# Two feed-forward, attention and convolution layers, then a two-branch attention block

A Trainium2 kernel in Tile, and a series of changes to it. Each change is traced through the code, then its result is given.

The kernel runs 256 tokens of width 1024 through two layers of feed-forward, mixer (attention heads plus a short convolution) and feed-forward, and then through `block2`. The projection weights come in units of 128 by 1024: `unit` has SP load each one into a `wr` tile, and `split` writes a rounded high part (`wh`, Activation) and the remainder (`wl`, DVE), from which `mm3` forms each product as three matmuls. `build` traces the program twice; the first trace records the order of units, and the second uses that plan to split `ahead` units ahead of use and to load `ahead_load` units ahead of the split. Attention heads are generators that `Weave` advances between projections, and `contract` accumulates the output products in four PSUM banks while `residual` adds them to `x` and queues the next transposes in `todo`. Tile adds the semaphores from tracked accesses; the queues named in `MAN` keep code order, and each tag has a fixed number of slots.

## The inputs

The reference program's inputs, by name, type and shape:

~~~text
x: float32 [1, 256, 1024]
ffn1_norm: float32 [2, 1024]
ffn1_wg: float32 [2, 1024, 2816]
ffn1_wu: float32 [2, 1024, 2816]
ffn1_wd: float32 [2, 2816, 1024]
mix_norm: float32 [2, 1024]
w_in: float32 [2, 1024, 2304]
conv_w: float32 [2, 3, 512]
attn_sink: float32 [2, 8]
w_out: float32 [2, 1024, 1024]
ffn2_norm: float32 [2, 1024]
ffn2_wg: float32 [2, 1024, 2816]
ffn2_wu: float32 [2, 1024, 2816]
ffn2_wd: float32 [2, 2816, 1024]
final_norm: float32 [1024]
meta_tokens_2: float32 [16, 1024]
norm_w_2: float32 [1, 1024]
w_in_2: float32 [1, 1024, 5696]
q_lat_norm_w_2: float32 [1, 256]
kv_lat_norm_w_2: float32 [1, 256]
w_uq_2: float32 [1, 256, 1536]
w_ukv_2: float32 [1, 256, 2048]
mla_qn_w_2: float32 [1, 128]
mla_qpe_w_2: float32 [1, 64]
mla_kn_w_2: float32 [1, 128]
mla_kpe_w_2: float32 [1, 64]
na_q_norm_w_2: float32 [1, 64]
na_k_norm_w_2: float32 [1, 64]
na_rel_bias_2: float32 [1, 16, 15, 31]
na_meta_bias_2: float32 [1, 16, 16]
w_out_2: float32 [1, 2048, 1024]
~~~

## The kernel

This version passes the check below. Parts that the changes do not touch are left out, as marked.

~~~python
import math
from contextlib import ExitStack
import numpy as np
import concourse.bass as bass
import concourse.bacc as bacc
import concourse.tile as tile
from concourse import mybir
from concourse.bass_utils import run_bass_kernel_spmd
from concourse.masks import make_identity
F32 = mybir.dt.float32
F32R = mybir.dt.float32r
U32 = mybir.dt.uint32
AF = mybir.ActivationFunctionType
ALU = mybir.AluOpType
AX = mybir.AxisListType
PSUM = bass.MemoryType.PSUM
DRAM = bass.MemoryType.DRAM
ENG = mybir.EngineType
P = 128
D = 1024
T = 256
NM = 16
TK = T + NM
KT = D // P
DFF = 2816
NG = DFF // 256
NF = DFF // P
DEPTH = 2
NH = 8
EPS = 1e-6
BIG = 1.0e30
NAH = 16
DRN = 7
WARM = 28
AHEAD, AHEAD_LOAD = 2, 4
G_F1, G_MX, G_F2 = 0, 16, 32
G_FIN, G_N2, G_CONV, G_LAT, G_HEAD = 48, 56, 64, 88, 92
G_ALL = 102
class Weave:
    def __init__(self, most=6):
        self.active, self.queue, self.most = [], [], most
    def add(self, gens):
        self.queue += gens
    def tick(self, start=1):
        for g in list(self.active):
            if next(g, self) is self:
                self.active.remove(g)
        while start and self.queue and len(self.active) < self.most:
            g = self.queue.pop(0)
            next(g)
            self.active.append(g)
            start -= 1
    def drain(self):
        while self.active or self.queue:
            self.tick()
class Ref:
    def __init__(self, name, idx=()):
        self.name, self.idx = name, idx
    def __getitem__(self, i):
        return Ref(self.name, self.idx + (i if isinstance(i, tuple) else (i,)))
class Kernel:
    def __init__(self, nc, tc, ctx, a, plan=None):
        self.plan, self.asked = plan, []
        self.at = self.n_load = self.n_split = 0
        self.ahead, self.ahead_load = AHEAD, AHEAD_LOAD
        self.pre = {}
        self.raws, self.units = [], []
        self.nc, self.tc, self.ctx, self.a = nc, tc, ctx, a
        pool = lambda name, **kw: ctx.enter_context(tc.tile_pool(name=name, **kw))
        self.cp = pool("cp", bufs=1)
        self.ring = pool("ring", bufs=1)
        self.xp = pool("xp", bufs=1)
        self.wp = pool("wp", bufs=1)
        self.sp = pool("sp", bufs=1)
        self.ps = pool("ps", bufs=1, space=PSUM)
        self.dp = pool("dp", bufs=1, space=DRAM)
        self.n = 0
        self.todo = []
    def nm(self, s):
        self.n += 1
        return f"{s}_{self.n}"
    def chunk(self, dt=F32, w=TK):
        return self.wp.tile([P, w], dt, tag="c", name=self.nm("c"), bufs=51)
    def small(self, w, tag="sm", p=P, bufs=24):
        return self.sp.tile([p, w], F32, tag=tag, name=self.nm(tag), bufs=bufs)
    def pp(self, dt=F32R):
        return self.wp.tile([P, 512], dt, tag="pp", name=self.nm("pp"), bufs=14)
    def ptile(self):
        return self.wp.tile([P, 384], F32, tag="p", name=self.nm("p"), bufs=6)
    def bank(self):
        return self.ps.tile([P, 512], F32, tag="ps", name=self.nm("ps"), bufs=8)
    def unit(self, src, pieces=1, mid=lambda: None):
        key = (src.name, src.idx)
        if self.plan is None:
            self.pre.pop(len(self.asked), lambda: None)()
            self.asked.append((key, pieces))
            raw, h, l = self.ring_tiles()
            self.load(raw, key, pieces)
            mid()
            self.split(raw, h, l)
            return h, l
        i = self.at
        self.at += 1
        assert self.plan[i][0] == key, (i, key, self.plan[i])
        n = len(self.plan)
        while self.n_load < min(i + 1 + self.ahead + self.ahead_load, n):
            self.pre.pop(self.n_load, lambda: None)()
            raw = self.ring.tile([P, 1024], F32, tag="wr", name=self.nm("wr"), bufs=5)
            self.load(raw, *self.plan[self.n_load])
            self.raws.append(raw)
            self.n_load += 1
        mid()
        while self.n_split < min(i + 1 + self.ahead, n):
            raw, pc = self.raws.pop(0), self.plan[self.n_split][1]
            h = self.ring.tile([P, 1024], F32R, tag="wh", name=self.nm("wh"), bufs=6)
            l = self.ring.tile([P, 1024], F32R, tag="wl", name=self.nm("wl"), bufs=6)
            w = 1024 // pc
            for j in range(pc):
                self.split(raw[:, j * w:(j + 1) * w], h[:, j * w:(j + 1) * w], l[:, j * w:(j + 1) * w])
            self.units.append((h, l))
            self.n_split += 1
        return self.units.pop(0)
    def load(self, raw, key, pieces):
        src = self.a[key[0]]
        for i in key[1]:
            src = src[i]
        w = 1024 // pieces
        for i in range(pieces):
            self.nc.sync.dma_start(out=raw[:, i * w:(i + 1) * w], in_=src[:, i * w:(i + 1) * w])
    def ring_tiles(self):
        return (self.ring.tile([P, 1024], F32, tag="wr", name=self.nm("wr"), bufs=5),
                self.ring.tile([P, 1024], F32R, tag="wh", name=self.nm("wh"), bufs=6),
                self.ring.tile([P, 1024], F32R, tag="wl", name=self.nm("wl"), bufs=6))
    def mm3(self, out, a, b, start, stop, skip=False):
        mm = self.nc.tensor.matmul
        kw = dict(skip_group_check=True) if skip else {}
        mm(out, lhsT=a[0], rhs=b[0], start=start, stop=False, **kw)
        mm(out, lhsT=a[0], rhs=b[1], start=False, stop=False, **kw)
        mm(out, lhsT=a[1], rhs=b[0], start=False, stop=stop, **kw)
    def split(self, src, h, l):
        self.nc.scalar.copy(h, src)
        self.nc.vector.tensor_tensor(out=l, in0=src, in1=h.bitcast(F32), op=ALU.subtract)
    def consts(self):
        nc, cp, a = self.nc, self.cp, self.a
        t = lambda w, name, p=P, dt=F32: cp.tile([p, w] if isinstance(w, int) else [p] + w, dt, name=name)
        self.ident = t(P, "ident")
        make_identity(nc, self.ident)
        self.ones = t(P, "ones")
        nc.vector.memset(self.ones, 1.0)
        self.mhalf = t(4, "mhalf")
        nc.vector.memset(self.mhalf, -0.5)
        nc.scalar.copy(t(4, "act0"), self.mhalf)
        self.gains = t(G_ALL, "gains")
        nc.sync.dma_start(out=self.gains, in_=a["gains"])
    def warm(self, n):
        ps = self.bank()
        for _ in range(n):
            self.nc.tensor.transpose(ps[:, :P], self.ones, self.ident)
    def load_x(self):
        nc = self.nc
        self.x = self.xp.tile([P, 2, D], F32, name="x")
        self.xt = [self.pp(F32) for _ in range(4)]
        def piece(q):
            self.pre[q] = lambda: nc.sync.dma_start(out=self.xt[q], in_=self.a["xT"][q])
        def rows(t):
            self.pre[4 + t] = lambda: nc.sync.dma_start(out=self.x[:, t, :], in_=self.a["x"][t])
        for q in range(4):
            piece(q)
        for t in range(2):
            rows(t)
        self.inv0 = [None, None]
    def xT_split(self, q):
        nc = self.nc
        for i in range(2):
            k = 2 * q + i
            g = self.gains[:, G_F1 + k:G_F1 + k + 1]
            src = self.xt[q][:, i * T:(i + 1) * T]
            nc.scalar.mul(self.xh[k][:, :T], src, g)
            nc.vector.scalar_tensor_tensor(out=self.xl[k][:, :T], in0=src, scalar=g, in1=self.xh[k][:, :T].bitcast(F32),
                                           op0=ALU.mult, op1=ALU.subtract)
    def late_consts(self):
        nc, cp, a = self.nc, self.cp, self.a
        t = lambda w, name, p=P, dt=F32: cp.tile([p, w] if isinstance(w, int) else [p] + w, dt, name=name)
        self.dist = t(384, "dist")
        nc.gpsimd.dma_start(out=self.dist, in_=a["dist"])
        self.sink = t(DEPTH * NH, "sink")
        nc.gpsimd.dma_start(out=self.sink, in_=a["sink"].partition_broadcast(P))
        self.sink8 = t(DEPTH * NH, "sink8")
        nc.vector.tensor_scalar(out=self.sink8, in0=self.sink, scalar1=8.0, scalar2=None, op0=ALU.mult)
        self.g2 = t(8, "g2")
        nc.vector.tensor_tensor(out=self.g2, in0=self.gains[:, G_FIN:G_FIN + 8], in1=self.gains[:, G_N2:G_N2 + 8], op=ALU.mult)
    def inv_tok(self, src, n, p=P):
        nc = self.nc
        s = self.small(2)
        for i in range(2):
            scr = self.pp(F32)
            nc.scalar.activation(scr[:p], src[:, i * 512:(i + 1) * 512], AF.Square, accum_out=s[:p, i:i + 1])
        nc.vector.tensor_tensor(out=s[:p, 0:1], in0=s[:p, 0:1], in1=s[:p, 1:2], op=ALU.add)
        return self.rs_tok(s[:, 0:1], n, p)
    def rs_tok(self, s, n, p=P):
        nc = self.nc
        m = self.small(1)
        nc.vector.tensor_scalar(out=m[:p], in0=s[:p], scalar1=1.0 / n, scalar2=EPS, op0=ALU.mult, op1=ALU.add)
        inv = self.small(1)
        nc.gpsimd.tensor_tensor(out=inv[:p], in0=m[:p], in1=self.mhalf[:p, :1], op=ALU.pow)
        return inv
    def new_xT(self):
        self.xh = [self.xp.tile([P, TK], F32R, tag=f"xh{k}", name=self.nm("xh")) for k in range(KT)]
        self.xl = [self.xp.tile([P, TK], F32R, tag=f"xl{k}", name=self.nm("xl")) for k in range(KT)]
    def xT_part(self, t, half, gain):
        nc = self.nc
        pss = [self.bank() for _ in range(2)]
        ks = [4 * half + i for i in range(4)]
        at = lambda i: pss[i // 2][:, (i % 2) * P:(i % 2 + 1) * P]
        cs = slice(t * P, (t + 1) * P)
        for i, k in enumerate(ks):
            nc.tensor.transpose(at(i), self.x[:, t, k * P:(k + 1) * P], self.ident)
        for i, k in enumerate(ks):
            nc.scalar.mul(self.xh[k][:, cs], at(i), gain[:, k:k + 1])
        for i, k in enumerate(ks):
            nc.vector.scalar_tensor_tensor(out=self.xl[k][:, cs], in0=at(i), scalar=gain[:, k:k + 1],
                                           in1=self.xh[k][:, cs].bitcast(F32), op0=ALU.mult, op1=ALU.subtract)
    def contract(self, items, finish, tail=4, mid=None):
        acc = {(t, half): self.bank() for half in range(2) for t in range(2)}
        n = len(items)
        got = {}
        def step(i, t, half):
            lh, w = got[i]
            self.mm3(acc[t, half], (lh[0][t], lh[1][t]),
                     (w[0][:, half * 512:half * 512 + 512], w[1][:, half * 512:half * 512 + 512]), i == 0, i == n - 1)
        for i in range(n - tail):
            got[i] = items[i]()
            for half in range(2):
                for t in range(2):
                    step(i, t, half)
            yield
        early = list(range(n - tail, n - tail // 2))
# ... lines 238 to 240 left out
        for i in early:
            for t in range(2):
                step(i, t, 0)
        if mid:
            mid()
        for i in early[:1]:
            for t in range(2):
                step(i, t, 1)
        for half in range(2):
            for t in range(2):
                for i in (early[1:] if half else []) + late:
                    if i not in got:
                        got[i] = items[i]()
                    step(i, t, half)
                    self.flush(3)
                finish(t, half, acc[t, half])
        yield
    def flush(self, age=0):
        while self.todo and self.todo[0][0] + 1 >= age:
            self.todo.pop(0)[1]()
        for e in self.todo:
            e[0] += 1
    def residual(self, scale, gain, last=False):
        nc = self.nc
        def finish(t, half, acc):
            xs = self.x[:, t, half * 512:half * 512 + 512]
            if scale == 1.0:
                nc.vector.tensor_tensor(out=xs, in0=acc, in1=xs, op=ALU.add)
            else:
                nc.vector.scalar_tensor_tensor(out=xs, in0=acc, scalar=scale, in1=xs, op0=ALU.mult, op1=ALU.add)
            if last:
                nc.sync.dma_start(out=self.a["out"][t, :, half * 512:half * 512 + 512], in_=xs)
                return
            if (t, half) == (0, 0):
                self.new_xT()
                self.inv = [None, None]
            self.todo.append([0, lambda: after(t, half)])
        def after(t, half):
            self.xT_part(t, half, gain)
            if half == 1:
                self.inv[t] = self.inv_tok(self.x[:, t, :], D)
        return finish
    def ffn(self, gu, wd, gain_next, extra=iter(()), first=False):
        nc = self.nc
        xh, xl = self.xh, self.xl
        hts, hs = {}, {}
        def act(j, banks):
            hs[j] = []
            inv = self.inv0
            for t in range(2):
                s = self.chunk()[:, :256]
                nc.scalar.activation(s, banks[t][:, :256], AF.Silu, scale=inv[t])
                h = self.chunk()[:, :256]
                nc.vector.scalar_tensor_tensor(out=h, in0=banks[t][:, 256:], scalar=inv[t], in1=s, op0=ALU.mult, op1=ALU.mult)
                hs[j].append(h)
        def mid(j):
            tb = self.bank()
            for t in range(2):
                for c in range(2):
                    nc.tensor.transpose(tb[:, c * 256 + t * P:c * 256 + (t + 1) * P], hs[j][t][:, c * P:(c + 1) * P], self.ident)
            hts[j] = self.pp(), self.pp()
            self.split(tb, *hts[j])
        def item(f):
            def get():
                w = self.unit(wd[f])
                o = (f % 2) * 256
                return tuple([x[:, o + t * P:o + (t + 1) * P] for t in range(2)] for x in hts[f // 2]), w
            return get
        down = None
        for j in range(NG):
            banks = [self.bank() for _ in range(2)]
            for q in range(4):
                if first and j == 0 and q == 0:
                    self.load_x()
                    self.ahead, self.ahead_load = 0, 2
                if first and j == 0:
                    u = self.unit(gu[j, q], 2 if q < 2 else 1, lambda: self.xT_split(q))
                else:
                    u = self.unit(gu[j, q])
                if first and j == 0 and q == 1:
                    self.ahead_load = AHEAD_LOAD
                if first and (j, q) in ((0, 3), (1, 0)):
                    self.inv0[j] = self.inv_tok(self.x[:, j, :], D)
                    self.ahead = j + 1
                for t in range(2):
                    for k in (2 * q, 2 * q + 1):
                        o = (k % 2) * 512
                        self.mm3(banks[t], (xh[k][:, t * P:(t + 1) * P], xl[k][:, t * P:(t + 1) * P]),
                                 (u[0][:, o:o + 512], u[1][:, o:o + 512]), k == 0, k == KT - 1)
                if j == 0 and q == 0 and not first:
                    self.flush()
                    self.inv0 = self.inv
                late = first and j == 1
                if late and q == 0:
                    act(0, prev)
                if q == (2 if late else 0) and j > 0:
                    mid(j - 1)
                for _ in range(2 * (q == 3) if late else (q in (1, 2) and 0 < j < NG - 1)):
                    if down is None:
                        down = self.contract([item(f) for f in range(NF)], self.residual(0.5, gain_next), mid=lambda: mid(NG - 1))
                    next(down)
            if first and j == 0:
                prev = banks
            else:
# ... lines 345 to 350 left out
    def bcast_inv(self, invs, width):
        nc = self.nc
        ps = self.bank()
        o = 0
        for inv, n in invs:
            dg = self.wp.tile([P, P], F32, tag="dg", name=self.nm("dg"), bufs=2)
            nc.vector.tensor_scalar(out=dg[:n, :n], in0=self.ident[:n, :n], scalar1=inv[:n], scalar2=None, op0=ALU.mult)
            nc.tensor.matmul(ps[:, o:o + n], lhsT=self.ones[:n, :], rhs=dg[:n, :n], start=True, stop=True)
            o += n
        return ps
    def proj_part(self, pr, ks):
        w, ps, n = pr
        for k in ks:
            self.mm3(ps[:, :n], (w[0][:, k * P:(k + 1) * P], w[1][:, k * P:(k + 1) * P]),
                     (self.xh[k][:, :n], self.xl[k][:, :n]), k == 0, k == KT - 1)
        return ps
    def proj(self, src, n):
        return self.proj_part((self.unit(src), self.bank(), n), range(KT))
    def proj_first(self, srcs):
        prs = [(self.unit(src), self.bank(), n) for src, n in srcs]
        for i, pr in enumerate(prs):
            self.proj_part(pr, range(4))
            if i == 1:
                self.flush()
        return [self.proj_part(pr, range(4, KT)) for pr in prs]
    def mixer(self, l, w_in, w_out, gain_next):
        nc = self.nc
        ib, ib2 = self.chunk()[:, :T], self.chunk()[:, :T]
        def scaled_split(ps):
            r = self.chunk()[:, :T]
            nc.vector.tensor_tensor(out=r, in0=ps[:, :T], in1=ib, op=ALU.mult)
            h, lo = self.chunk(F32R)[:, :T], self.chunk(F32R)[:, :T]
            self.split(r, h, lo)
            return h, lo
        cat, q, kv, wv = {}, {}, {}, Weave()
        def values(ps):
            vT = self.chunk()[:, :T]
            nc.vector.tensor_tensor(out=vT, in0=ps[:, :T], in1=ib, op=ALU.mult)
            kv["vT"] = vT
        def values2():
            pv = self.bank()
            for b in range(2):
                nc.tensor.transpose(pv[:, b * P:(b + 1) * P], kv["vT"][:, b * P:(b + 1) * P], self.ident)
            kv["v"] = self.chunk(F32R)[:, :T], self.chunk(F32R)[:, :T]
            self.split(pv[:, :T], *kv["v"])
        def soft(c, e):
            head = c + 4 * e
            r0 = 64 * e
            k = kv["k"]
            sl = -8.0 * 2.0 ** (-8.0 * (head + 1) / NH)
            ps = self.bank()
            for b in range(2):
                o, n = (0, P) if b == 0 else (P, 2 * P)
                self.mm3(ps[:, o:o + n], (q[c][0][r0:r0 + 64, b * P:(b + 1) * P], q[c][1][r0:r0 + 64, b * P:(b + 1) * P]),
                         (k[0][r0:r0 + 64, :n], k[1][r0:r0 + 64, :n]), True, True)
            p = self.ptile()
            nc.scalar.mul(p, self.dist, sl)
            m = self.small(2)
            i = l * NH + head
            for b, cs in ((0, slice(0, P)), (1, slice(P, 384))):
                nc.vector.tensor_tensor_reduce(out=p[:, cs], in0=ps[:, cs], in1=p[:, cs], scale=1.0, scalar=self.sink8[:, i:i + 1],
                                               op0=ALU.add, op1=ALU.max, accum_out=m[:, b:b + 1])
            nm = self.small(2)
            nc.vector.tensor_scalar(out=nm, in0=m, scalar1=-0.125, scalar2=None, op0=ALU.mult)
            su = self.small(2)
            nc.scalar.activation(p[:, :P], p[:, :P], AF.Exp, bias=nm[:, 0:1], scale=0.125, accum_out=su[:, 0:1])
            nc.scalar.activation(p[:, P:384], p[:, P:384], AF.Exp, bias=nm[:, 1:2], scale=0.125, accum_out=su[:, 1:2])
            yield
            den = self.small(2)
            nc.scalar.activation(den, nm, AF.Exp, bias=self.sink[:, i:i + 1])
            nc.vector.tensor_tensor(out=den, in0=den, in1=su, op=ALU.add)
            rd = self.small(2)
            nc.vector.reciprocal(rd, den)
            nc.vector.tensor_scalar(out=p[:, :P], in0=p[:, :P], scalar1=rd[:, 0:1], scalar2=None, op0=ALU.mult)
            nc.vector.tensor_scalar(out=p[:, P:384], in0=p[:, P:384], scalar1=rd[:, 1:2], scalar2=None, op0=ALU.mult)
            yield
            pt = self.bank()
            for i3 in range(3):
                nc.tensor.transpose(pt[:, i3 * P:(i3 + 1) * P], p[:, i3 * P:(i3 + 1) * P], self.ident)
            ph, pl = self.pp(), self.pp()
            self.split(pt[:, :384], ph[:, :384], pl[:, :384])
            yield
            yield
            vh, vl = kv["v"]
            po = self.bank()
            self.mm3(po[:, :T], (vh[:, :P], vl[:, :P]), (ph[:, :T], pl[:, :T]), True, False, skip=True)
            self.mm3(po[:, P:T], (vh[:, P:], vl[:, P:]), (ph[:, T:384], pl[:, T:384]), False, True, skip=True)
            if c not in cat:
                cat[c] = self.chunk(F32R)[:, :T], self.chunk(F32R)[:, :T]
            self.split(po[r0:r0 + 64, :T], cat[c][0][r0:r0 + 64], cat[c][1][r0:r0 + 64])
        def conv(c):
            g = G_CONV + 12 * l + c
            pc = self.proj(w_in[6 + 3 * c], T)
            cc = self.chunk()[:, :T]
            nc.vector.tensor_tensor(out=cc, in0=pc[:, :T], in1=ib2, op=ALU.mult)
            yield
            ph = self.proj(w_in[7 + 3 * c], T)
            u = self.chunk()
            nc.vector.memset(u[:, 0:2], 0.0)
            nc.vector.tensor_tensor(out=u[:, 2:2 + T], in0=ph[:, :T], in1=cc, op=ALU.mult)
            y = self.chunk()[:, :T]
            nc.scalar.mul(y, u[:, 2:2 + T], self.gains[:, g + 8:g + 9])
            nc.vector.scalar_tensor_tensor(out=y, in0=u[:, 1:1 + T], scalar=self.gains[:, g + 4:g + 5], in1=y, op0=ALU.mult, op1=ALU.add)
            nc.vector.scalar_tensor_tensor(out=y, in0=u[:, 0:T], scalar=self.gains[:, g:g + 1], in1=y, op0=ALU.mult, op1=ALU.add)
            nc.vector.tensor_tensor(out=y, in0=y, in1=ib, op=ALU.mult)
            yield
            pb = self.proj(w_in[8 + 3 * c], T)
            nc.vector.tensor_tensor(out=y, in0=pb[:, :T], in1=y, op=ALU.mult)
            cat[4 + c] = self.chunk(F32R)[:, :T], self.chunk(F32R)[:, :T]
            self.split(y, *cat[4 + c])
            yield
        def item(c):
            def get():
                w = self.unit(w_out[c])
                h, lo = cat[c]
                return ([h[:, t * P:(t + 1) * P] for t in range(2)], [lo[:, t * P:(t + 1) * P] for t in range(2)]), w
            return get
        p_k, p_q, p_v, p_q1 = self.proj_first([(w_in[c], T) for c in (0, 2, 1, 3)])
        inv = self.inv
        ps = self.bcast_inv([(inv[0], P), (inv[1], P)], T)
        nc.scalar.copy(ib, ps[:, :T])
        kv["k"] = scaled_split(p_k)
        q[0] = scaled_split(p_q)
        values(p_v)
        q[1] = scaled_split(p_q1)
        nc.scalar.activation(ib2, ps[:, :T], AF.Square)
        wv.add([soft(0, 0), soft(0, 1), soft(1, 0), soft(1, 1)])
        for c in (2, 3):
            q[c] = scaled_split(self.proj(w_in[2 + c], T))
            wv.add([soft(c, 0), soft(c, 1)])
            wv.tick()
        values2()
        for c in range(4):
            for _ in conv(c):
                wv.tick()
        out = self.contract([item(c) for c in (4, 5, 6, 7, 0, 1, 2, 3)], self.residual(1.0, gain_next))
        for _ in range(4):
            next(out)
            wv.tick()
        wv.drain()
        for _ in out:
            pass
    def rsqrt(self, m, p=P, w=TK):
        nc = self.nc
        y = self.chunk()[:p, :w]
        nc.scalar.activation(y, m, AF.Ln)
        nc.scalar.activation(y, y, AF.Exp, scale=-0.5)
        t = self.chunk()[:p, :w]
        nc.vector.tensor_tensor(out=t, in0=y, in1=y, op=ALU.mult)
        nc.vector.scalar_tensor_tensor(out=t, in0=t, scalar=-0.5, in1=m, op0=ALU.mult, op1=ALU.mult)
        nc.vector.scalar_tensor_tensor(out=y, in0=t, scalar=1.5, in1=y, op0=ALU.add, op1=ALU.mult)
        return y
    def block2_early(self):
        nc, cp, a, sp = self.nc, self.cp, self.a, self.sp
        t = lambda w, name, p=P, dt=F32: cp.tile([p, w] if isinstance(w, int) else [p] + w, dt, name=name)
        self.metaT = t([KT, NM], "metaT")
        nc.gpsimd.dma_start(out=self.metaT, in_=a["metaT"])
        meta = [self.pp(F32) for _ in range(2)]
        s = t(2, "ms")
        for i in range(2):
            nc.gpsimd.dma_start(out=meta[i][:NM], in_=a["meta"][:, i * 512:(i + 1) * 512])
            scr = self.pp(F32)
            nc.scalar.activation(scr[:NM], meta[i][:NM], AF.Square, accum_out=s[:NM, i:i + 1])
        nc.vector.tensor_tensor(out=s[:NM, 0:1], in0=s[:NM, 0:1], in1=s[:NM, 1:2], op=ALU.add)
        m = t(1, "mm")
        nc.vector.tensor_scalar(out=m[:NM], in0=s[:NM, 0:1], scalar1=1.0 / D, scalar2=EPS, op0=ALU.mult, op1=ALU.add)
        self.inv_meta = t(1, "minv")
        nc.gpsimd.tensor_tensor(out=self.inv_meta[:NM], in0=m[:NM], in1=self.mhalf[:NM, :1], op=ALU.pow)
        self.mbias = t(NAH * NM, "mbias")
        nc.gpsimd.dma_start(out=self.mbias, in_=a["meta_bias"].partition_broadcast(P))
    def block2_tables(self):
        self.block2_early()
        yield
        yield from self.block2_consts()
        yield from self.bias_tables()
    def bias_tables(self):
        nc, a = self.nc, self.a
        self.scratch = self.dp.tile([NAH, DRN, 64 * P], F32, name="scratch")
        mask = self.cp.tile([P, P], F32, name="namask")
        nc.gpsimd.dma_start(out=mask, in_=a["namask"])
        src = a["rel_bias"]
        flat = self.scratch.rearrange("(e h) r (q c) -> e q (h r) c", e=2, c=P)
        n = 8 * DRN
        for i in range(0, n, 4):
            tb = self.wp.tile([P, 2, TK], F32, tag="nb", name=self.nm("nb"), bufs=2).rearrange("p b c -> p (b c)")[:, :512]
            for e in range(2):
                sl = bass.AP(tensor=src.tensor, offset=src.offset + (e * n + i) * P, ap=[[0, 64], [1, 4 * P]])
                nc.gpsimd.dma_start(out=tb[64 * e:64 * e + 64], in_=sl)
            t3 = tb.rearrange("p (r c) -> p r c", c=P)
            nc.gpsimd.tensor_tensor(out=t3, in0=t3, in1=mask[:, None, :].to_broadcast([P, 4, P]), op=ALU.add)
            for e in range(2):
                nc.gpsimd.dma_start(out=flat[e][:, i:i + 4], in_=t3[64 * e:64 * e + 64])
            yield
    def block2_consts(self):
        nc, cp, a = self.nc, self.cp, self.a
        t = lambda w, name, p=P, dt=F32: cp.tile([p, w] if isinstance(w, int) else [p] + w, dt, name=name)
        self.cosT = self.chunk()
        nc.gpsimd.dma_start(out=self.cosT, in_=a["cosT"])
        self.sinT = self.chunk()
        nc.gpsimd.dma_start(out=self.sinT, in_=a["sinT"])
        self.perm = t(P, "perm")
        nc.gpsimd.dma_start(out=self.perm, in_=a["perm"])
        self.ind1 = t([8, 16], "ind1")
        nc.gpsimd.dma_start(out=self.ind1, in_=a["ind1"])
        self.ind2 = t([8, 16], "ind2")
        nc.gpsimd.dma_start(out=self.ind2, in_=a["ind2"])
        self.id16 = t(16, "id16", 16, F32R)
        nc.vector.tensor_copy(out=self.id16, in_=self.ident[:16, :16])
# ... lines 559 to 562 left out
        gh = G_HEAD
        self.gk = t(2, "gk")
        nc.vector.tensor_tensor(out=self.gk[:, 0:1], in0=g[:, gh:gh + 1], in1=g[:, gh + 2:gh + 3], op=ALU.mult)
        nc.vector.scalar_tensor_tensor(out=self.gk[:, 1:2], in0=g[:, gh + 6:gh + 7], scalar=0.125, in1=g[:, gh + 7:gh + 8], op0=ALU.mult, op1=ALU.mult)
        self.rope = {}
        for name, gi in (("q", 1), ("k", 3)):
            c = t(TK, "rope_cos_" + name)
            s = t(TK, "rope_sin_" + name)
            sw = gh + (8 if name == "q" else 9)
            nc.vector.tensor_scalar(out=c, in0=self.cosT, scalar1=g[:, gh + gi:gh + gi + 1], scalar2=None, op0=ALU.mult)
            nc.vector.tensor_scalar(out=s, in0=self.sinT, scalar1=g[:, sw:sw + 1], scalar2=None, op0=ALU.mult)
            self.rope[name] = (c, s)
            yield
    def block2(self, w2, wuq, wukv, wv, wo):
        nc = self.nc
        for k in range(KT):
            h, l = self.xh[k][:, T:TK], self.xl[k][:, T:TK]
            nw = self.gains[:, G_N2 + k:G_N2 + k + 1]
            nc.scalar.mul(h, self.metaT[:, k, :], nw)
            nc.vector.scalar_tensor_tensor(out=l, in0=self.metaT[:, k, :], scalar=nw, in1=h.bitcast(F32), op0=ALU.mult, op1=ALU.subtract)
        tb = self.cp.tile([P, TK], F32, name="totbc")
        et = self.cp.tile([P, TK], F32, name="epst")
        def totals():
            tot = []
            fg = [self.pp(F32) for _ in range(2)]
            for half in range(2):
                nc.gpsimd.dma_start(out=fg[half], in_=self.a["final_norm"][half * 512:half * 512 + 512].partition_broadcast(P))
            for t in range(2):
                for half in range(2):
# ... lines 592 to 597 left out
            return tot
        def raw(ps, n):
            r = self.chunk()[:, :n]
            nc.vector.tensor_tensor(out=r, in0=ps[:, :n], in1=tb[:, :n], op=ALU.mult)
            return r
        def copied(ps, n):
            r = self.chunk()[:, :n]
            nc.scalar.copy(r, ps[:, :n])
            return r
        def lat(pss, n):
            rs, sqs = [], []
            for c in range(2):
                r = copied(pss[c], n)
                s = self.chunk()[:, :n]
                nc.scalar.activation(s, pss[c][:, :n], AF.Square)
                rs.append(r)
                sqs.append(s)
            nc.vector.tensor_tensor(out=sqs[0], in0=sqs[0], in1=sqs[1], op=ALU.add)
            return rs, sqs[0]
# ... lines 617 to 631 left out
        def squared(r, n):
            s = self.chunk()
            nc.scalar.activation(s[:, :n], r, AF.Square)
            if n < TK:
                nc.vector.memset(s[:, n:TK], 1.0)
            return s
# ... lines 638 to 650 left out
            def spread(item):
                r, n, two, c, _ = item
                o = self.bank()
                lt = self.bt[:, c, :] if two else self.id16[:, c:c + 1].to_broadcast([16, P])
                nc.tensor.matmul(o[:, :n], lhsT=lt, rhs=h[:, :n], start=True, stop=False)
                nc.tensor.matmul(o[:, :n], lhsT=lt, rhs=l[:, :n], start=False, stop=True)
                return o[:, :n]
            return spread
        def halves(r):
            h, l = self.chunk(F32R)[:, :r.shape[1]], self.chunk(F32R)[:, :r.shape[1]]
            self.split(r, h, l)
            return h, l
        def normed(item, spread, gain=None):
            r = item[0]
            o = spread(item)
            if gain is None:
                nc.vector.tensor_tensor(out=r, in0=o, in1=r, op=ALU.mult)
            else:
                nc.vector.scalar_tensor_tensor(out=r, in0=r, scalar=gain, in1=o, op0=ALU.mult, op1=ALU.mult)
            return halves(r)
        def roped(item, spread, which):
            r, n = item[0], item[1]
            cs, sn = self.rope[which]
            ps = self.bank()
            nc.tensor.matmul(ps[:, :n], lhsT=self.perm, rhs=r, start=True, stop=True)
            t = self.chunk()[:, :n]
            nc.vector.tensor_tensor(out=t, in0=ps[:, :n], in1=sn[:, :n], op=ALU.mult)
            nc.vector.tensor_tensor(out=r, in0=r, in1=cs[:, :n], op=ALU.mult)
            nc.vector.tensor_tensor(out=r, in0=r, in1=t, op=ALU.add)
            o = spread(item)
            nc.vector.tensor_tensor(out=r, in0=o, in1=r, op=ALU.mult)
            return halves(r)
        kts = ((0, P), (P, P), (T, NM))
        kpe = []
        def mla_up(g):
            def up(u, j, x, n):
                ps = self.bank()
                for k in range(2):
                    o = j * 256 + k * P
                    self.mm3(ps[:, :n], (u[0][:, o:o + P], u[1][:, o:o + P]), x[k], k == 0, k == 1)
                r = copied(ps, n)
                return r, n, squared(ps[:, :n], n)
# ... lines 693 to 735 left out
            wv_.active.append(ready())
        def probs(src, dst, sc, mx, act):
            nm = self.small(1)
            nc.vector.tensor_scalar(out=nm, in0=mx, scalar1=-sc, scalar2=None, op0=ALU.mult)
            su = self.small(1)
            nc.scalar.activation(dst, src, AF.Exp, bias=nm, scale=sc, accum_out=su)
            rd = self.small(1)
            nc.vector.reciprocal(rd, su)
            if act:
                nc.scalar.mul(dst, dst, rd)
            else:
                nc.vector.tensor_scalar(out=dst, in0=dst, scalar1=rd, scalar2=None, op0=ALU.mult)
        def transposed(ps2):
            pa, pb = self.bank(), self.bank()
            for b in range(2):
                for i, (o, n) in enumerate(kts):
                    dst = pa[:, i * T + b * P:i * T + b * P + P] if i < 2 else pb[:NM, b * P:(b + 1) * P]
                    nc.tensor.transpose(dst, ps2[b][:, o:o + n], self.ident)
            h, l = self.pp(), self.pp()
            self.split(pa, h, l)
            h2, l2 = self.chunk(F32R)[:NM, :T], self.chunk(F32R)[:NM, :T]
            self.split(pb[:NM, :T], h2, l2)
            return [(h[:, :T], l[:, :T]), (h[:, T:], l[:, T:]), (h2, l2)]
        def pv(pts, v):
            po = self.bank()
            for i in range(3):
                self.mm3(po[:, :T], v[i], pts[i], i == 0, i == 2)
            return po
# ... lines 764 to 823 left out
        def na_bias(hd):
            bias = self.wp.tile([P, 2, TK], F32, tag="nb", name=self.nm("nb"), bufs=2)
            sc = self.scratch[hd]
            for b in range(2):
                for q in range(2):
                    r = 3 - 2 * b - q
                    src = bass.AP(tensor=sc.tensor, offset=sc.offset + r * 64 * P + 63, ap=[[P - 1, 64], [64 * P, 4], [1, 64]])
                    nc.gpsimd.dma_start(out=bias[64 * q:64 * q + 64, b, :T].rearrange("p (r c) -> p r c", c=64), in_=src)
                nc.gpsimd.tensor_copy(out=bias[:, b, T:TK], in_=self.mbias[:, hd * NM:(hd + 1) * NM])
            return bias
# ... lines 834 to 862 left out
        def item(c):
            def get():
                w = self.unit(wo[c])
                h, lo = y[c]
                return ([h[:, t * P:(t + 1) * P] for t in range(2)], [lo[:, t * P:(t + 1) * P] for t in range(2)]), w
            return get
# ... lines 869 to 877 left out
        def gates(n):
            for _ in range(n):
                ps = self.proj(w2[29 + g_at[0]], T)
                g = raw(ps, T)
                nc.scalar.activation(g, g, AF.Silu)
                gate.append(g)
                g_at[0] += 1
                tick()
# ... lines 886 to 912 left out
        for b in (2, 3):
            for _ in na_proj(b):
                tick()
        out = self.contract([item(c) for c in range(16)], self.residual(1.0, None, last=True))
        for c in range(12):
            while c not in y:
                tick()
            next(out)
            tick()
        wv_.drain()
        for _ in out:
            pass
    def run(self):
        a = self.a
        self.consts()
        self.new_xT()
        self.warm(WARM)
        g = self.gains
        for l in range(DEPTH):
            self.ffn(Ref("gu1")[l], Ref("wd1")[l], g[:, G_MX + 8 * l:G_MX + 8 * l + 8], first=l == 0)
            if l == 0:
                self.late_consts()
            self.mixer(l, Ref("w_in")[l], Ref("w_out")[l], g[:, G_F2 + 8 * l:G_F2 + 8 * l + 8])
            self.ffn(Ref("gu2")[l], Ref("wd2")[l], g[:, G_F1 + 8:G_F1 + 16] if l == 0 else self.g2,
                     self.block2_tables() if l == 0 else iter(()))
        self.block2(*[Ref(n) for n in ("w_in2", "wuq", "wukv", "wv", "w_out2")])
def prepare(inp):
    f = np.float32
    A = {}
    x = np.asarray(inp["x"])[0]
    A["x"] = x.reshape(2, P, D)
    A["xT"] = x.T.reshape(4, 2, P, T).transpose(0, 2, 1, 3).reshape(4, P, 2 * T)
    cols = lambda v: np.asarray(v).reshape(-1, P).T
    conv = np.asarray(inp["conv_w"])
    lane = lambda v: np.tile(np.asarray(v)[0], P // np.asarray(v)[0].size)
    roll = lambda v: np.tile(np.concatenate([np.asarray(v)[0][32:], np.asarray(v)[0][:32]]), 2)
    heads = [lane(inp["mla_qn_w_2"]), lane(inp["mla_qpe_w_2"]), lane(inp["mla_kn_w_2"]), lane(inp["mla_kpe_w_2"])]
    zero = np.zeros(P, f)
    heads += [zero, zero, lane(inp["na_q_norm_w_2"]), lane(inp["na_k_norm_w_2"]), roll(inp["mla_qpe_w_2"]), roll(inp["mla_kpe_w_2"])]
    A["gains"] = np.concatenate(
        [cols(inp["ffn1_norm"]), cols(inp["mix_norm"]), cols(inp["ffn2_norm"]), cols(inp["final_norm"]),
         cols(inp["norm_w_2"]), cols(conv), cols(inp["q_lat_norm_w_2"]), cols(inp["kv_lat_norm_w_2"]),
         np.stack(heads, 1)], axis=1)
    assert A["gains"].shape == (P, G_ALL)
    def gu(wg, wu):
        w = np.stack([np.asarray(wg), np.asarray(wu)], 1)
        w = w.reshape(DEPTH, 2, 4, 2, P, NG, 256)
        return w.transpose(0, 5, 2, 4, 3, 1, 6).reshape(DEPTH, NG, 4, P, 1024)
# ... lines 961 to 964 left out
    def chunks(w):
        return w.reshape(KT, P, -1, P).transpose(2, 1, 0, 3).reshape(-1, P, 1024)
# ... lines 967 to 1010 left out
    A["namask"] = np.tile(mask, (2, 1))
# ... lines 1012 to 1014 left out
    A["cosT"] = np.tile(np.cos(ang).T.astype(f), (4, 1))
    A["sinT"] = np.tile(np.sin(ang).T.astype(f), (4, 1))
# ... lines 1017 to 1026 left out
        ind2[:64, c, 2 * c] = 1.0 / 64
        ind2[64:, c, 2 * c + 1] = 1.0 / 64
    A["ind1"], A["ind2"] = ind1, ind2
    return {k: np.ascontiguousarray(v) for k, v in A.items()}
class Stop(Exception):
    pass
MAN = {ENG.PE, ENG.Pool, ENG.SP, ENG.Activation, ENG.DVE}
def build(nc, arrays):
    try:
        build1(bacc.Bacc("TRN2", target_bir_lowering=False, num_devices=1), arrays)
    except Stop as e:
        plan = e.args[0]
    build1(nc, arrays, plan)
def build1(nc, arrays, plan=None):
    a = {k: nc.dram_tensor(k, v.shape, mybir.dt.from_np(v.dtype), kind="ExternalInput").ap() for k, v in arrays.items()}
    a["out"] = nc.dram_tensor("out", (2, P, D), F32, kind="ExternalOutput").ap()
    with tile.TileContext(nc) as tc, ExitStack() as ctx:
        with tc.manual_schedule(engines=MAN if plan else {ENG.PE, ENG.Pool, ENG.SP}):
            k = Kernel(nc, tc, ctx, a, plan)
            k.run()
            if plan is None:
                raise Stop(k.asked)
def kernel(**inputs):
    nc = bacc.Bacc("TRN2", target_bir_lowering=False, num_devices=1)
    arrays = prepare(inputs)
    build(nc, arrays)
    r = run_bass_kernel_spmd(nc, [arrays], core_ids=[0])
    return r.results[0]["out"].reshape(1, T, D)
~~~

## The check

Each version is built for the chip and then run in the instruction-level simulator with its race detector on. The run must end, and the outputs must be finite and agree with the reference within bounds. A version can fail by a data race (a PSUM bank conflict among them), a semaphore race, a deadlock, NaN or inf, wrong values, a read of memory that it has not written, or a refusal by the build. The simulator fills memory that was never written with NaN and refuses most reads of bytes that still belong to an earlier tile. Tile gives a tile its slot at its first write; tiles of one tag take their slots in the order in which the code first writes them, while other ready work may be reordered; a deadlock over slots is found when the kernel is built.

## Change 1, to the kernel above

~~~diff
--- before.py
+++ after.py
@@ -32,6 +32,7 @@
 NAH = 16
 DRN = 7
 WARM = 28
+POOLED = ("w_in", "w_in2", "w_out2", "wuq", "wukv", "wv")
 AHEAD, AHEAD_LOAD = 2, 4
 G_F1, G_MX, G_F2 = 0, 16, 32
 G_FIN, G_N2, G_CONV, G_LAT, G_HEAD = 48, 56, 64, 88, 92
@@ -928,13 +929,16 @@
         self.new_xT()
         self.warm(WARM)
         g = self.gains
+        man = lambda: self.tc.manual_schedule(engines={ENG.Activation, ENG.DVE})
         for l in range(DEPTH):
-            self.ffn(Ref("gu1")[l], Ref("wd1")[l], g[:, G_MX + 8 * l:G_MX + 8 * l + 8], first=l == 0)
+            with man():
+                self.ffn(Ref("gu1")[l], Ref("wd1")[l], g[:, G_MX + 8 * l:G_MX + 8 * l + 8], first=l == 0)
             if l == 0:
                 self.late_consts()
             self.mixer(l, Ref("w_in")[l], Ref("w_out")[l], g[:, G_F2 + 8 * l:G_F2 + 8 * l + 8])
-            self.ffn(Ref("gu2")[l], Ref("wd2")[l], g[:, G_F1 + 8:G_F1 + 16] if l == 0 else self.g2,
-                     self.block2_tables() if l == 0 else iter(()))
+            with man():
+                self.ffn(Ref("gu2")[l], Ref("wd2")[l], g[:, G_F1 + 8:G_F1 + 16] if l == 0 else self.g2,
+                         self.block2_tables() if l == 0 else iter(()))
         self.block2(*[Ref(n) for n in ("w_in2", "wuq", "wukv", "wv", "w_out2")])
 def prepare(inp):
     f = np.float32
@@ -1030,7 +1034,7 @@
     return {k: np.ascontiguousarray(v) for k, v in A.items()}
 class Stop(Exception):
     pass
-MAN = {ENG.PE, ENG.Pool, ENG.SP, ENG.Activation, ENG.DVE}
+MAN = {ENG.PE, ENG.Pool, ENG.SP}
 def build(nc, arrays):
     try:
         build1(bacc.Bacc("TRN2", target_bir_lowering=False, num_devices=1), arrays)
~~~

The change keeps the Activation and DVE queues in code order only inside the `ffn` calls and lets the scheduler order them elsewhere; `POOLED` is defined but not read. Two things are to be checked: whether slots of `c`, `pp` and `ps` can always be freed in `mixer` and `block2` with PE, Pool and SP in code order, and whether those three stay in code order inside `man()`.

In `mixer`, code order keeps alive in `c` at most the tiles `ib`, `ib2` and `vT`, the pairs of `k`, `v`, four `q` and eight `cat`, and `cc`, `u`, `y` of one `conv`: 34 of 51 slots. `ps` needs at most six of 8 banks, four of `proj_first` beside two of `xT_part`, and `Weave` admits six heads, so `soft` holds at most 12 of 14 `pp`. In `mixer` and `block2` alike a tag hands out slots in code order, so running one ready instruction never takes the slot for which another is next. The diff alters no tile, `bufs` or access. It removes Activation and DVE order edges, which can make instructions ready earlier and block none, so slots that come free with five ordered queues come free with three.

`build1` holds its `manual_schedule` open around `k.run()`, and `man()` opens inside it. If the inner set joins the outer, `ffn` has five ordered queues. If it replaces it, more edges go and the same argument applies; tracked accesses still order the matmuls of each bank.

Verdict: it passes the check.

Result: the version passed the check.

## Change 2, to the kernel above

~~~diff
--- before.py
+++ after.py
@@ -566,8 +566,8 @@
         nc.vector.scalar_tensor_tensor(out=self.gk[:, 1:2], in0=g[:, gh + 6:gh + 7], scalar=0.125, in1=g[:, gh + 7:gh + 8], op0=ALU.mult, op1=ALU.mult)
         self.rope = {}
         for name, gi in (("q", 1), ("k", 3)):
-            c = t(TK, "rope_cos_" + name)
-            s = t(TK, "rope_sin_" + name)
+            c = t(TK, "cos" + name)
+            s = t(TK, "sin" + name)
             sw = gh + (8 if name == "q" else 9)
             nc.vector.tensor_scalar(out=c, in0=self.cosT, scalar1=g[:, gh + gi:gh + gi + 1], scalar2=None, op0=ALU.mult)
             nc.vector.tensor_scalar(out=s, in0=self.sinT, scalar1=g[:, sw:sw + 1], scalar2=None, op0=ALU.mult)
~~~

The change renames the four rope tables that `block2_consts` allocates in pool `cp` to `cosq`, `sinq`, `cosk` and `sink`. Two things are to be checked: whether `roped` reads through `self.rope` the same cosine and sine tables that `block2_consts` writes, and whether every tile of `cp` that is live at once with these tables, under its printed name, has a slot of its own.

`block2_consts` stores `self.rope[name] = (c, s)`, and `roped` takes `cs, sn = self.rope[which]`. Both sides handle the tile objects, so a name does not decide which table is read, and the first place holds.

Pool `cp` has `bufs=1`, and `t` passes `name=` without `tag=`, so the name is the tag. `late_consts` already has `self.sink = t(DEPTH * NH, "sink")`, which `soft` reads as `bias=self.sink[:, i:i + 1]` with `i = l * NH + head`, in the mixer of `l = 0` and again in that of `l = 1`. `"sin" + name` for `k` gives the same tag. `block2_tables` is the `extra` of the second `ffn` of `l = 0`, ahead of the second mixer, so the `tensor_scalar` that first writes this table waits for the single slot.

DVE keeps code order. The slot is freed by the second mixer's exponentials, which need `nm`, a DVE result queued behind that write. Behind it also stand the subtractions of `split`: weight tiles stay unreleased, all five `wr` slots fill, and SP's next load waits. The build deadlocks.

Verdict: it deadlocks.

Result: the version deadlocked.

~~~text
DeadlockException: Deadlock detected!
Tile wr_768_3500 (needed by I-3501, InstDMACopy from kernel.py::129) is waiting for a slot of tag 'wr' of pool 'ring' (bufs=5); all of that tag's slots are held by wr_744_3380, wr_747_3398, wr_750_3416, wr_753_3434, wr_762_3473.
Tile sink_3468 (needed by I-3470, InstTensorScalarPtr from kernel.py::573) is waiting for a slot of tag 'sink' (without tag= or offset=, a tile's tag is its name) of pool 'cp' (bufs=1); all of that tag's slots are held by sink_1683.
If the tiles on a line above must be live at the same time, raise bufs= for their tag or give some of them another tag.
  line 1052, in kernel: build(nc, arrays)
  line 1039, in build: build1(nc, arrays, plan)
  line 1043, in build1: with tile.TileContext(nc) as tc, ExitStack() as ctx:
~~~

## Change 3, to the kernel above

~~~diff
--- before.py
+++ after.py
@@ -62,8 +62,7 @@
     def __init__(self, nc, tc, ctx, a, plan=None):
         self.plan, self.asked = plan, []
         self.at = self.n_load = self.n_split = 0
-        self.ahead, self.ahead_load = AHEAD, AHEAD_LOAD
-        self.pre = {}
+        self.ahead = AHEAD
         self.raws, self.units = [], []
         self.nc, self.tc, self.ctx, self.a = nc, tc, ctx, a
         pool = lambda name, **kw: ctx.enter_context(tc.tile_pool(name=name, **kw))
@@ -89,27 +88,23 @@
         return self.wp.tile([P, 384], F32, tag="p", name=self.nm("p"), bufs=6)
     def bank(self):
         return self.ps.tile([P, 512], F32, tag="ps", name=self.nm("ps"), bufs=8)
-    def unit(self, src, pieces=1, mid=lambda: None):
+    def unit(self, src, pieces=1):
         key = (src.name, src.idx)
         if self.plan is None:
-            self.pre.pop(len(self.asked), lambda: None)()
             self.asked.append((key, pieces))
             raw, h, l = self.ring_tiles()
             self.load(raw, key, pieces)
-            mid()
             self.split(raw, h, l)
             return h, l
         i = self.at
         self.at += 1
         assert self.plan[i][0] == key, (i, key, self.plan[i])
         n = len(self.plan)
-        while self.n_load < min(i + 1 + self.ahead + self.ahead_load, n):
-            self.pre.pop(self.n_load, lambda: None)()
+        while self.n_load < min(i + 1 + self.ahead + AHEAD_LOAD, n):
             raw = self.ring.tile([P, 1024], F32, tag="wr", name=self.nm("wr"), bufs=5)
             self.load(raw, *self.plan[self.n_load])
             self.raws.append(raw)
             self.n_load += 1
-        mid()
         while self.n_split < min(i + 1 + self.ahead, n):
             raw, pc = self.raws.pop(0), self.plan[self.n_split][1]
             h = self.ring.tile([P, 1024], F32R, tag="wh", name=self.nm("wh"), bufs=6)
@@ -156,35 +151,30 @@
         ps = self.bank()
         for _ in range(n):
             self.nc.tensor.transpose(ps[:, :P], self.ones, self.ident)
-    def load_x(self):
+    def xT_load(self, q):
         nc = self.nc
-        self.x = self.xp.tile([P, 2, D], F32, name="x")
-        self.xt = [self.pp(F32) for _ in range(4)]
-        def piece(q):
-            self.pre[q] = lambda: nc.sync.dma_start(out=self.xt[q], in_=self.a["xT"][q])
-        def rows(t):
-            self.pre[4 + t] = lambda: nc.sync.dma_start(out=self.x[:, t, :], in_=self.a["x"][t])
-        for q in range(4):
-            piece(q)
-        for t in range(2):
-            rows(t)
-        self.inv0 = [None, None]
-    def xT_split(self, q):
-        nc = self.nc
+        r = self.pp(F32)
+        nc.sync.dma_start(out=r, in_=self.a["xT"][q])
         for i in range(2):
             k = 2 * q + i
             g = self.gains[:, G_F1 + k:G_F1 + k + 1]
-            src = self.xt[q][:, i * T:(i + 1) * T]
+            src = r[:, i * T:(i + 1) * T]
             nc.scalar.mul(self.xh[k][:, :T], src, g)
             nc.vector.scalar_tensor_tensor(out=self.xl[k][:, :T], in0=src, scalar=g, in1=self.xh[k][:, :T].bitcast(F32),
                                            op0=ALU.mult, op1=ALU.subtract)
+    def load_x(self, t):
+        if t == 0:
+            self.x = self.xp.tile([P, 2, D], F32, name="x")
+            self.inv0 = []
+        self.nc.sync.dma_start(out=self.x[:, t, :], in_=self.a["x"][t])
+        self.inv0.append(self.inv_tok(self.x[:, t, :], D))
     def late_consts(self):
         nc, cp, a = self.nc, self.cp, self.a
         t = lambda w, name, p=P, dt=F32: cp.tile([p, w] if isinstance(w, int) else [p] + w, dt, name=name)
         self.dist = t(384, "dist")
-        nc.gpsimd.dma_start(out=self.dist, in_=a["dist"])
+        nc.sync.dma_start(out=self.dist, in_=a["dist"])
         self.sink = t(DEPTH * NH, "sink")
-        nc.gpsimd.dma_start(out=self.sink, in_=a["sink"].partition_broadcast(P))
+        nc.sync.dma_start(out=self.sink, in_=a["sink"].partition_broadcast(P))
         self.sink8 = t(DEPTH * NH, "sink8")
         nc.vector.tensor_scalar(out=self.sink8, in0=self.sink, scalar1=8.0, scalar2=None, op0=ALU.mult)
         self.g2 = t(8, "g2")
@@ -310,18 +300,11 @@
         for j in range(NG):
             banks = [self.bank() for _ in range(2)]
             for q in range(4):
-                if first and j == 0 and q == 0:
-                    self.load_x()
-                    self.ahead, self.ahead_load = 0, 2
                 if first and j == 0:
-                    u = self.unit(gu[j, q], 2 if q < 2 else 1, lambda: self.xT_split(q))
-                else:
-                    u = self.unit(gu[j, q])
-                if first and j == 0 and q == 1:
-                    self.ahead_load = AHEAD_LOAD
+                    self.xT_load(q)
+                u = self.unit(gu[j, q], 2 if first and j == 0 and q < 2 else 1)
                 if first and (j, q) in ((0, 3), (1, 0)):
-                    self.inv0[j] = self.inv_tok(self.x[:, j, :], D)
-                    self.ahead = j + 1
+                    self.load_x(j)
                 for t in range(2):
                     for k in (2 * q, 2 * q + 1):
                         o = (k % 2) * 512
@@ -504,11 +487,11 @@
         nc, cp, a, sp = self.nc, self.cp, self.a, self.sp
         t = lambda w, name, p=P, dt=F32: cp.tile([p, w] if isinstance(w, int) else [p] + w, dt, name=name)
         self.metaT = t([KT, NM], "metaT")
-        nc.gpsimd.dma_start(out=self.metaT, in_=a["metaT"])
+        nc.sync.dma_start(out=self.metaT, in_=a["metaT"])
         meta = [self.pp(F32) for _ in range(2)]
         s = t(2, "ms")
         for i in range(2):
-            nc.gpsimd.dma_start(out=meta[i][:NM], in_=a["meta"][:, i * 512:(i + 1) * 512])
+            nc.sync.dma_start(out=meta[i][:NM], in_=a["meta"][:, i * 512:(i + 1) * 512])
             scr = self.pp(F32)
             nc.scalar.activation(scr[:NM], meta[i][:NM], AF.Square, accum_out=s[:NM, i:i + 1])
         nc.vector.tensor_tensor(out=s[:NM, 0:1], in0=s[:NM, 0:1], in1=s[:NM, 1:2], op=ALU.add)
@@ -517,7 +500,7 @@
         self.inv_meta = t(1, "minv")
         nc.gpsimd.tensor_tensor(out=self.inv_meta[:NM], in0=m[:NM], in1=self.mhalf[:NM, :1], op=ALU.pow)
         self.mbias = t(NAH * NM, "mbias")
-        nc.gpsimd.dma_start(out=self.mbias, in_=a["meta_bias"].partition_broadcast(P))
+        nc.sync.dma_start(out=self.mbias, in_=a["meta_bias"].partition_broadcast(P))
     def block2_tables(self):
         self.block2_early()
         yield
@@ -527,7 +510,7 @@
         nc, a = self.nc, self.a
         self.scratch = self.dp.tile([NAH, DRN, 64 * P], F32, name="scratch")
         mask = self.cp.tile([P, P], F32, name="namask")
-        nc.gpsimd.dma_start(out=mask, in_=a["namask"])
+        nc.sync.dma_start(out=mask, in_=a["namask"])
         src = a["rel_bias"]
         flat = self.scratch.rearrange("(e h) r (q c) -> e q (h r) c", e=2, c=P)
         n = 8 * DRN
~~~

The change drops the `pre` hooks and the start-up `ahead` settings, loads `xT` and `x` where they are used, and moves several constant loads from the gpsimd to the sync queue. Two things are to be checked: whether no SP load waits for a `wr` or `pp` slot whose release needs a later SP load, and whether `self.inv0` holds both entries before `act` reads them.

The first `unit` call loads units 0 to 6 into five `wr` slots, so loads 5 and 6 wait for the splits of units 0 and 1. Those splits need raws already issued, two of six `wh` slots, and on Activation and DVE stand behind `xT_load(0)`, whose piece SP issued before them. In each later call i that still loads, `n_load - n_split` is 4 before the load, and the load of unit i + 6 takes the fifth slot, freed by the split of unit i + 1 in the call before. After (1, 0) the distances ahead are those of the kernel above, so `wh` holds the same units. In `ffn`, code order keeps in `pp` at most two pairs of `hts`, one `xT` piece or two `meta` tiles, and scratch, under 14. The moved loads read only inputs, and `dist`, `sink`, `metaT`, `mbias` and `namask` each have their own `cp` slot. No SP load needs a later one.

`load_x(0)` at (0, 3) creates `self.inv0` and appends its first entry; `load_x(1)` at (1, 0) appends the second. `act(0, prev)` stands further down in that same (1, 0) pass, and at `j == 0` the code only sets `prev = banks`. Both entries exist when `act` indexes them.

Verdict: it passes the check.

Result: the version passed the check.

## Change 4, to the kernel above

~~~diff
--- before.py
+++ after.py
@@ -415,9 +415,10 @@
             su = self.small(2)
             nc.scalar.activation(p[:, :P], p[:, :P], AF.Exp, bias=nm[:, 0:1], scale=0.125, accum_out=su[:, 0:1])
             nc.scalar.activation(p[:, P:384], p[:, P:384], AF.Exp, bias=nm[:, 1:2], scale=0.125, accum_out=su[:, 1:2])
-            yield
             den = self.small(2)
             nc.scalar.activation(den, nm, AF.Exp, bias=self.sink[:, i:i + 1])
+            yield
+            yield
             nc.vector.tensor_tensor(out=den, in0=den, in1=su, op=ALU.add)
             rd = self.small(2)
             nc.vector.reciprocal(rd, den)
@@ -474,11 +475,13 @@
         values(p_v)
         q[1] = scaled_split(p_q1)
         nc.scalar.activation(ib2, ps[:, :T], AF.Square)
-        wv.add([soft(0, 0), soft(0, 1), soft(1, 0), soft(1, 1)])
-        for c in (2, 3):
-            q[c] = scaled_split(self.proj(w_in[2 + c], T))
-            wv.add([soft(c, 0), soft(c, 1)])
-            wv.tick()
+        heads = []
+        for c in range(4):
+            if c > 1:
+                q[c] = scaled_split(self.proj(w_in[2 + c], T))
+            heads += [soft(c, 0), soft(c, 1)]
+        wv.add(heads)
+        wv.tick()
         values2()
         for c in range(4):
             for _ in conv(c):
~~~

The change computes `den`'s exponential before the first yield of `soft`, adds one yield there, and queues all eight heads after the last query projection. Two things are to be checked: whether `p`, `nm`, `su` and `den` of the heads in flight fit the `p` and `sm` slots, and whether `kv["v"]` and each `cat[c]` are written before `soft` and the output contraction read them.

Each `tick` advances every active head and starts one from the queue, if any. `soft` now has five yields, so a head started at tick s normalises at s + 2, transposes at s + 3 and ends at s + 5. A `p` tile lives from s to s + 3, so four are live at most, against 6 slots. `m` and `nm` have their last readers before the first yield; `su` and `den` live to s + 2, where `rd` joins them. One tick sees at most 2 tiles of the head before, 3 of the normalising head and 4 of the new one: 9 of 24 `sm` slots.

All `q[c]` are written before `wv.add(heads)`. The first tick runs one head up to its first yield, then `values2()` writes `kv["v"]`; the first read of it comes at tick 6. Four `conv` generators of three yields bring the total to 13 ticks. The eight heads start at ticks 1 to 8, and the last ends at tick 13, so `cat[0]` to `cat[3]` are written before `contract` starts. `conv` writes `cat[4]` to `cat[7]` before its last yield, also ahead of the contraction.

Verdict: it passes the check.

Result: the version passed the check.

## Change 5, on top of change 3

~~~diff
--- before.py
+++ after.py
@@ -32,7 +32,7 @@
 NAH = 16
 DRN = 7
 WARM = 28
-AHEAD, AHEAD_LOAD = 2, 4
+AHEAD, AHEAD_LOAD = 3, 4
 G_F1, G_MX, G_F2 = 0, 16, 32
 G_FIN, G_N2, G_CONV, G_LAT, G_HEAD = 48, 56, 64, 88, 92
 G_ALL = 102
~~~

The change raises `AHEAD` from 2 to 3, so that `unit` splits and loads weights one unit further ahead. Two things are to be checked: whether the five `wr` slots let SP issue each load without waiting on a split that needs a later load, and whether the six `wh` and `wl` slots suffice where `proj_first` takes four units before finishing with the first.

In call i `unit` loads through unit i + 7 and splits through unit i + 3. Four raws are unsplit before each later load, so it takes the fifth `wr` slot; in the first call loads 5 to 7 wait for splits of units 0 to 2, which need no later load. The first place holds on its own.

Call the mixer's first units u0, u1 and so on. The call for `wd[21]` has split u0 to u2. `proj_first` then takes u0 to u3 before any `proj_part`, and these calls split u3, u4, u5 and u6. Six `wh` slots hold u0 to u5, so on Activation, in code order, the copy for u6 waits. The slot of u0 is freed by `range(4, KT)`, whose matmuls read columns 128 to 255 of `xh[4]` to `xh[7]`. `finish` for (1, 1) queues their `xT_part` after the contraction's last `flush(3)`, and it is traced in `self.flush()` at `i == 1`, so its `nc.scalar.mul` stands behind that copy. The circle closes. Raws u6 to u10 fill all five `wr` slots, and SP stops at the next load.

Verdict: it deadlocks.

Result: the version deadlocked.

~~~text
DeadlockException: Deadlock detected!
Tile wh_388_1720 (needed by I-1722, InstTensorCopy from kernel.py::136) is waiting for a slot of tag 'wh' of pool 'ring' (bufs=6); all of that tag's slots are held by wh_335_1542, wh_341_1575, wh_344_1584, wh_376_1699, wh_380_1706, wh_384_1713.
Tile wr_411_1874 (needed by I-1875, InstDMACopy from kernel.py::124) is waiting for a slot of tag 'wr' of pool 'ring' (bufs=5); all of that tag's slots are held by wr_343_1582, wr_375_1697, wr_379_1704, wr_383_1711, wr_387_1718.
If the tiles on a line above must be live at the same time, raise bufs= for their tag or give some of them another tag.
  line 1035, in kernel: build(nc, arrays)
  line 1022, in build: build1(nc, arrays, plan)
  line 1026, in build1: with tile.TileContext(nc) as tc, ExitStack() as ctx:
~~~
